# A change to a kernel

A Trainium2 kernel in Tile for eight cores. Each change is traced through the code before it is run; then its result is given, and at the end why.

## The inputs

From the reference program:

~~~python
D_MODEL = 1024
BATCH = 1
SEQ = 256
DEPTH = 2
CHUNK = 64
Q_BLOCK = 128
EPS = 1e-6
GLA_HEADS = 4
GLA_DK = 64
GLA_DV = 128
GLA_RANK = 16
GLA_TAU = 16.0
DSA_HEADS = 4
DSA_HD = 128
IDX_HEADS = 8
IDX_HD = 64
TOPK_MAX = 256
DIFF_HEADS = 4
DIFF_HD = 64
BR_W = 512
N_BRANCH = 3
SIZES = [
    GLA_HEADS * GLA_DK, GLA_HEADS * GLA_DK, GLA_HEADS * GLA_DV, GLA_RANK, BR_W,
    DSA_HEADS * DSA_HD, DSA_HEADS * DSA_HD, DSA_HEADS * DSA_HD,
    IDX_HEADS * IDX_HD, IDX_HD, IDX_HEADS, BR_W,
    DIFF_HEADS * 2 * DIFF_HD, DIFF_HEADS * 2 * DIFF_HD, DIFF_HEADS * 2 * DIFF_HD, BR_W,
    N_BRANCH * D_MODEL,
]
N_IN = int(sum(SIZES))
SPLIT_AT = [int(s) for s in np.cumsum(SIZES)[:-1]]
kernel_name = "hybrid_gla_dsa_diff_chunk_causal"
F32 = jnp.float32
_drawn_inputs = setup_float32
def setup_float32(seed: int = 0) -> dict:
    key = jax.random.key(0)
    ks = jax.random.split(key, 16)
    nrm = jax.random.normal
    L = DEPTH
    return {
        "x": nrm(ks[0], (BATCH, SEQ, D_MODEL), F32),
        "norm_g": 1.0 + 0.02 * nrm(ks[1], (L, D_MODEL), F32),
        "w_in": nrm(ks[2], (L, D_MODEL, N_IN), F32) * D_MODEL ** -0.5,
        "gla_wa2": nrm(ks[3], (L, GLA_RANK, GLA_HEADS * GLA_DK), F32) * GLA_RANK ** -0.5,
        "gla_ba": 1.0 + 0.1 * nrm(ks[4], (L, GLA_HEADS * GLA_DK), F32),
        "gla_norm_g": 1.0 + 0.02 * nrm(ks[5], (L, GLA_DV), F32),
        "dsa_qn_g": 1.0 + 0.02 * nrm(ks[6], (L, DSA_HD), F32),
        "dsa_kn_g": 1.0 + 0.02 * nrm(ks[7], (L, DSA_HD), F32),
        "diff_qn_g": 1.0 + 0.02 * nrm(ks[8], (L, DIFF_HD), F32),
        "diff_kn_g": 1.0 + 0.02 * nrm(ks[9], (L, DIFF_HD), F32),
        "diff_lq1": 0.1 * nrm(ks[10], (L, DIFF_HD), F32),
        "diff_lk1": 0.1 * nrm(ks[11], (L, DIFF_HD), F32),
        "diff_lq2": 0.1 * nrm(ks[12], (L, DIFF_HD), F32),
        "diff_lk2": 0.1 * nrm(ks[13], (L, DIFF_HD), F32),
        "w_br": nrm(ks[14], (L, N_BRANCH, BR_W, D_MODEL), F32) * BR_W ** -0.5,
        "w_out": nrm(ks[15], (L, D_MODEL, D_MODEL), F32) * D_MODEL ** -0.5,
    }
def setup_float32(seed=0):
    import zlib
    import numpy as np
    out = dict(_drawn_inputs(seed))
    spreads = {}
    factors = {'gla_norm_g': 5.429,
     'dsa_qn_g': 8.0,
     'dsa_kn_g': 8.0,
     'diff_qn_g': 6.161,
     'diff_kn_g': 6.248,
     'diff_lq1': 3.288,
     'diff_lk1': 4.727,
     'diff_lq2': 8.0,
     'diff_lk2': 8.0}
    for name, (base, spread) in spreads.items():
        noise = np.random.default_rng([zlib.crc32(name.encode()), seed]).standard_normal(out[name].shape)
        drawn = base * np.exp(spread * noise) if base else spread * noise
        out[name] = __import__('jax').numpy.asarray(drawn.astype(out[name].dtype))
    for name, factor in factors.items():
        out[name] = (out[name] * factor).astype(out[name].dtype)
    return out
def setup_inputs():
    return {k: jnp.asarray(v).astype(jnp.bfloat16) for k, v in setup_float32(0).items()}
~~~

## The kernel

This version passes the check below.

~~~python
import math
import numpy as np
from concourse import mybir
import concourse.bass as bass
from concourse.replica_groups import get_cc_xor_peer_info
F32 = mybir.dt.float32
F16 = mybir.dt.float16
BF = mybir.dt.bfloat16
ALU = mybir.AluOpType
AF = mybir.ActivationFunctionType
AX = mybir.AxisListType
NEG = -1.0e30
EPS = 1e-6
G8 = [list(range(8))]
DEPTH_LD = 3
W0 = 5
W1 = 7
def input_shard_spec():
    return {}
def _consts():
    eye = np.eye(128, dtype=np.float32)
    sel = np.zeros((128, 2, 32), np.float32)
    for r in range(8):
        for p in range(16):
            for t in range(2):
                sel[r * 16 + p, t, t * 16 + p] = 1.0
    cf = sel.reshape(128, 64)
    later = np.zeros((2, 128, 6, 128), np.float32)
    dead = np.zeros((2, 1, 2, 2, 128), np.float32)
    tok = np.arange(256)
    for s in range(2):
        for n in range(2):
            end = 64 * (2 * s + n + 1)
            full = (tok[:, None] > tok[None, :]) & (tok[:, None] < end)
            for i, (a, b) in enumerate(((0, 0), (1, 0), (1, 1))):
                later[s, :, n * 3 + i, :] = full[128 * a:128 * a + 128, 128 * b:128 * b + 128] / 16.0
            dead[s, 0, n] = np.where(tok < end, 0.0, -30000.0).reshape(2, 128)
    import ml_dtypes
    bfnp = ml_dtypes.bfloat16
    vis_a = np.zeros((2, 128, 256), np.float32)
    for s in range(2):
        for q in range(128):
            vis_a[s, q, 64 * (2 * s + q // 64 + 1):] = NEG
    vis_i = np.zeros((8, 32, 256), np.float32)
    for c in range(8):
        for t in range(2):
            for p in range(16):
                vis_i[c, t * 16 + p, 64 * (2 * t + c // 4 + 1):] = NEG
    tab = np.concatenate([later.reshape(2, 128, 768), vis_a, np.stack([cf, cf]),
                          np.stack([np.ones((128, 1)), np.zeros((128, 1))])], axis=2)
    tab = np.concatenate([tab, np.zeros((2, 128, 7))], axis=2)
    return (tab.astype(bfnp), dead.reshape(2, 512).astype(bfnp), vis_i.astype(bfnp), eye.astype(bfnp))
def kernel(tc, ins, outs):
    with tc.manual_schedule():
        _body(tc, ins, outs)
def _body(tc, ins, outs):
    nc = tc.nc
    x, out = ins["x"], outs[0]
    w_in, w_br, w_out = ins["w_in"], ins["w_br"], ins["w_out"]
    POOL = mybir.EngineType.Pool
    tab_np, de_np, vi_np, eye_np = _consts()
    tab_d = nc.inline_tensor(tab_np, name="c_tab")
    de_d = nc.inline_tensor(de_np, name="c_dead")
    vi_d = nc.inline_tensor(vi_np, name="c_visi")
    eye_d = nc.inline_tensor(eye_np, name="c_eye")
    mm = nc.tensor.matmul
    V, A, P, sq = nc.vector, nc.scalar, nc.gpsimd, nc.sync
    with tc.sbuf_pool(name="sb", bufs=1) as sb, tc.sbuf_pool(name="wk", bufs=2) as wk, \
            tc.psum_pool(name="ps", bufs=7) as pp, tc.psum_pool(name="pd", bufs=1) as ppd:
        def T(shape, dt, name):
            return sb.tile(shape, dt, name=name)
        def W(shape, dt, name):
            return wk.tile(shape, dt, name=name)
        def PS(parts, shape, dt=F32):
            n = 1
            for v in shape:
                n *= v
            t = pp.tile([128, 512], F32, name="bank")
            a = t[0:parts, 0:n]
            if len(shape) == 2:
                a = a.rearrange("p (a b) -> p a b", a=shape[0])
            elif len(shape) == 3:
                a = a.rearrange("p (a b c) -> p a b c", a=shape[0], b=shape[1])
            return a
        rows = T([24, 128], BF, "rows")
        A.dma_start(out=rows[0:16, :], in_=ins["norm_g"][:, :].rearrange("l (k p) -> (l k) p", p=128))
        rowl = T([1, 512], BF, "rowl")
        for i, nm in enumerate(("diff_lq1", "diff_lq2", "diff_lk1", "diff_lk2")):
            A.dma_start(out=rowl[0:1, 128 * i:128 * i + 128].rearrange("a (l d) -> a l d", l=2),
                        in_=ins[nm][:, :].rearrange("(a l) d -> a l d", a=1))
        identb = T([128, 128], BF, "identb")
        sq.dma_start(out=identb[:], in_=eye_d[:, :])
        xt = [T([128, 1024], BF, f"x{t}") for t in range(2)]
        for t in range(2):
            sq.dma_start(out=xt[t][:], in_=x[0, t * 128:(t + 1) * 128, :])
        A.preload_act_table_set("natural_log_exp_and_others")
        wrm = T([128, 512], BF, "wrm")
        V.memset(wrm[:], 0.5)
        wps = ppd.tile([128, 512], F32, name="wps")
        def warm(n, w=512):
            for _ in range(n):
                mm(wps[:, 0:w], lhsT=wrm[:, 0:128], rhs=wrm[:, 0:w], start=True, stop=True)
        pid = nc.partition_id()
        why = "partition_id() is in range(8)"
        h = nc.s_assert_within(pid >> 1, 0, 3, skip_runtime_bounds_check_because=why)
        s = nc.s_assert_within(pid & 1, 0, 1, skip_runtime_bounds_check_because=why)
        visi = T([32, 256], BF, "visi")
        rowa = T([1, 384], BF, "rowa")
        tab = T([128, 1096], BF, "tab")
        later = tab[:, 0:768].rearrange("p (i q) -> p i q", i=6)
        visa = tab[:, 768:1024]
        sel = T([128, 2, 32], F32, "sel")
        dead = T([1, 4, 128], BF, "dead")
        onesr = T([1, 64], BF, "onesr")
        V.memset(onesr[:], 1.0)
        wa2b = T([16, 2, 64], BF, "wa2b")
        sink = T([1, 64], BF, "sink")
        sinks = {BF: sink, F16: T([1, 64], F16, "sinkh"), F32: T([1, 64], F32, "sinkf")}
        loads, gates_n = [], [0]
        def ld(dst, src, depth=DEPTH_LD):
            if len(loads) >= depth:
                g = loads[-depth]
                n = gates_n[0]
                gates_n[0] += 1
                sq.dma_start(out=sink[0:1, n:n + 1], in_=g)
            sq.dma_start(out=dst, in_=src)
            one = dst
            while len(one.shape) > 2:
                one = one[:, 0]
            loads.append(one[0:1, 0:1])
        widx, wm, wg, wb, wo = [], [], [], [], []
        for l in range(2):
            widx.append(T([128, 8, 152], BF, f"widx{l}"))
            wm.append([T([128, 8, 256], BF, f"wx{l}"), T([128, 8, 320], BF, f"wy{l}"),
                   T([128, 8, 128], BF, f"wz{l}")])
            wg.append([T([128, 8, 128], BF, f"wg{l}_{m}") for m in range(3)])
            wb.append([T([128, 4, 128], BF, f"wb{l}_{m}") for m in range(3)])
            wo.append(T([128, 8, 128], BF, f"wo{l}"))
        def layer_loads(l):
            wv = w_in[l].rearrange("(k p) c -> p k c", p=128)
            q = [(widx[l][:, :, 64:136], wv[:, :, 3600:3672]),
                 (widx[l][:, :, 0:64], wv[:, :, bass.ds(pid * 64 + 3088, 64)]),
                 (widx[l][:, :, 136:152], wv[:, :, 1024:1040])]
            blocks = [(0, 0, 128, h * 128 + 4696 - s * 512), (0, 128, 128, h * 128 + 2064 - s * 512),
                      (1, 0, 64, h * 64 + 256 - s * 256), (1, 64, 128, h * 128 + 512 + s * 528),
                      (1, 192, 128, h * 128 + 5208 + s * 512), (2, 0, 128, h * 128 + 2576 + s * 1096)]
            q += [(wm[l][i][:, :, o:o + n], wv[:, :, bass.ds(c0, n)]) for (i, o, n, c0) in blocks]
            q += [(wg[l][m][:], wv[:, :, bass.ds(pid * 128 + 6232 + m * 1024, 128)]) for m in (1, 0, 2)]
            q += [(wb[l][m][:], w_br[l, m].rearrange("(h p) c -> p h c", p=128)[:, :, bass.ds(pid * 128, 128)])
                  for m in (1, 0, 2)]
            q += [(wo[l][:], w_out[l].rearrange("(k p) c -> p k c", p=128)[:, :, bass.ds(pid * 128, 128)])]
            return q
        q0, q1 = layer_loads(0), layer_loads(1)
        def after(ap, q):
            n = gates_n[0]
            gates_n[0] += 1
            sq.dma_start(out=sinks[ap.dtype][0:1, n:n + 1], in_=ap)
            for dst, src in q:
                sq.dma_start(out=dst, in_=src)
        def small_loads():
            P.dma_start(out=visi[:], in_=vi_d[bass.ds(pid, 1), :, :].rearrange("a q k -> (a q) k"))
            P.dma_start(out=rows[16:18, :], in_=ins["dsa_qn_g"][:, :])
            P.dma_start(out=rows[18:20, :], in_=ins["dsa_kn_g"][:, :])
            for j in range(2):
                P.dma_start(out=rows[20:22, 64 * j:64 * j + 64], in_=ins["diff_qn_g"][:, :])
                P.dma_start(out=rows[22:24, 64 * j:64 * j + 64], in_=ins["diff_kn_g"][:, :])
            P.dma_start(out=rowa[0:1, 0:256].rearrange("a (l d) -> a l d", l=2),
                        in_=ins["gla_norm_g"][:, :].rearrange("(a l) d -> a l d", a=1))
            P.dma_start(out=rowa[0:1, 256:384].rearrange("a (l d) -> a l d", l=2),
                        in_=ins["gla_ba"][:, bass.ds(h * 64, 64)].rearrange("(a l) d -> a l d", a=1))
            P.dma_start(out=wa2b[:], in_=ins["gla_wa2"][:, :, bass.ds(h * 64, 64)].rearrange("l r d -> r l d"))
            P.dma_start(out=dead[:], in_=de_d[bass.ds(s, 1)].rearrange("a (n k) -> a n k", n=4))
            P.dma_start(out=tab[:], in_=tab_d[bass.ds(s, 1)].rearrange("a p k -> (a p) k"))
        R = []
        for l in range(2):
            d = {}
            d["G"] = T([128, 2, 256], F32, f"G{l}")
            d["MB"] = T([128, 2, 256], BF, f"MB{l}")
            d["XT"] = T([128, 4, 2, 128], F16, f"XT{l}")
            d["KY"] = T([128, 4, 448], F16, f"KY{l}")
            d["YA"] = T([128, 8, 2, 128], F16, f"YA{l}")
            d["YB"] = T([128, 8, 1, 128], F16, f"YB{l}")
            d["M"] = T([128, 8, 256], F16, f"M{l}")
            R.append(d)
        hT1 = T([128, 8, 256], F16, "hT1")
        ssr = T([128, 8, 2], F32, "ssr")
        oall = T([128, 2, 8, 128], BF, "oall")
        shared = [t[:] for d in R for t in d.values()] + [hT1[:], ssr[:], oall[:]]
        identf = T([128, 128], F32, "identf")
        identh = T([128, 128], F16, "identh")
        onesb = T([1, 128], BF, "onesb")
        onesf = T([128, 128], F32, "onesf")
        epst = T([128, 1], F32, "epst")
        LI = [0.8 - 0.6 * math.exp(-0.3 * l) for l in range(2)]
        V.memset(onesb[:], 1.0)
        V.memset(onesf[:], 1.0)
        V.memset(epst[:], EPS)
        def rsqrt(o, i, scale, bias=0.0):
            A.activation(o, i, AF.Ln, scale=scale, bias=epst[0:i.shape[0], :])
            A.activation(o, o, AF.Exp, scale=-0.5, bias=bias)
        cols = T([128, 16], F32, "cols")
        gns = T([128, 8], F32, "gns")
        gains = T([128, 4], F32, "gains")
        gown = T([128, 1], F32, "gown")
        bc = T([128, 2, 3, 128], F32, "bc")
        nlam = T([128, 2], F32, "nlam")
        wa2f = T([16, 2, 64], F32, "wa2f")
        for l in range(2):
            V.memset(bc[:, l, 1, :], 1.0 - LI[l])
            V.memset(bc[:, l, 2, :], 1.0)
        gx2 = T([128, 2, 2], F32, "gx2")
        hT0 = T([128, 8, 256], F16, "hT0")
        ss0 = T([128, 2], F32, "ss0")
        with tc.collective(replica_groups=G8, shared_outs=shared, sems=22) as cc:
            sems = list(cc.sems)
            def bcast(dst, src, sem, **kw):
                return cc.remote_dma_broadcast_einops(dst, src, remote_sem=sem, **kw)
            def pair(dst_fn, src_fn, sem):
                for arm in tc.SwitchCoreId([POOL], n=128):
                    pi = get_cc_xor_peer_info(arm.logical, 1, node_id_4=arm.node_id_4)
                    r = arm.logical % 2
                    cc.remote_dma(dst_fn(r), src_fn(r), remote_sem=sem, pid=pi.peer_pid,
                                  routing_id=pi.peer_routing_id, dma_engine_mask=pi.peer_dma_mask)
            small_loads()
            for i, (dst, src) in enumerate(q0[:6]):
                if i < 3:
                    sq.dma_start(out=dst, in_=src)
                else:
                    ld(dst, src)
            warm(W0)
            p = PS(128, [16])
            mm(p, lhsT=rows[0:16, :], rhs=identb[0:16, 0:16], start=True, stop=True)
            V.tensor_copy(cols[:], p)
            banks = [PS(128, [2, 256]) for _ in range(4)]
            for t in range(2):
                for k in range(8):
                    mm(banks[k // 2][:, k % 2, t * 128:t * 128 + 128], lhsT=xt[t][:, k * 128:k * 128 + 128],
                       rhs=identb[:], start=True, stop=True)
            for k in range(8):
                g = cols[:, k:k + 1]
                if k // 2 % 2 == 0:
                    V.tensor_scalar(hT0[:, k, :], banks[k // 2][:, k % 2, :], g, None, op0=ALU.mult)
                else:
                    A.activation(hT0[:, k, :], banks[k // 2][:, k % 2, :], AF.Copy, scale=g)
            V.tensor_copy(identh[:], identb[:])
            V.tensor_copy(identf[:], identb[:])
            V.tensor_copy(gown[:], cols[:, bass.ds(pid + 8, 1)])
            def late_consts():
                V.tensor_copy(sel[:].rearrange("p t q -> p (t q)"), tab[:, 1024:1088])
                V.tensor_copy(wa2f[:], wa2b[:])
                ns = W([128, 1], F32, "ns")
                V.tensor_copy(ns[:], tab[:, 1088:1089])
                p = PS(128, [8])
                mm(p, lhsT=rows[:, :], rhs=identb[0:24, 16:24], start=True, stop=True)
                V.tensor_copy(gns[:], p)
                V.scalar_tensor_tensor(gains[:, 0:2], gns[:, 0:2], 128 ** -0.5, gns[:, 2:4], op0=ALU.mult, op1=ALU.mult)
                V.scalar_tensor_tensor(gains[:, 2:4], gns[:, 4:6], 64 ** -0.5, gns[:, 6:8], op0=ALU.mult, op1=ALU.mult)
                gxt = W([128, 4], F32, "gxt")
                V.tensor_scalar(gxt[:], gains[:], -1.0, ns[:], op0=ALU.add, op1=ALU.mult)
                for i in range(2):
                    V.tensor_scalar(gx2[:, :, i], gxt[:, 2 - 2 * i:4 - 2 * i], 1.0, None, op0=ALU.add)
                p = PS(128, [256])
                mm(p, lhsT=onesb[:], rhs=rowa[:, 0:256], start=True, stop=True)
                A.activation(bc[:, :, 0, :], p.rearrange("p (l c) -> p l c", l=2), AF.Copy)
            lprod = T([1, 256], F32, "lprod")
            lexp, nlam1 = T([1, 4], F32, "lexp"), T([1, 2], F32, "nlam1")
            def lam_sum():
                P.tensor_tensor(lprod[:], rowl[:, 0:256], rowl[:, 256:512], op=ALU.mult)
                lv = lprod[:].rearrange("a (i d) -> a i d", i=4)
                for w in (32, 16, 8, 4, 2, 1):
                    P.tensor_tensor(lv[:, :, 0:w], lv[:, :, 0:w], lv[:, :, w:2 * w], op=ALU.add)
            def lam_exp():
                A.activation(lexp[:], lprod[:].rearrange("a (i d) -> a i d", i=4)[:, :, 0], AF.Exp)
                P.tensor_tensor(nlam1[:], lexp[:, 2:4], lexp[:, 0:2], op=ALU.subtract)
            def lam_out():
                p = PS(128, [2])
                mm(p, lhsT=onesf[0:1, :], rhs=nlam1[:], start=True, stop=True)
                for l in range(2):
                    V.tensor_scalar(nlam[:, l:l + 1], p[:, l:l + 1], -LI[l], None, op0=ALU.add)
            xnT = None
            for l in range(2):
                d = R[l]
                XT, KY = d["XT"], d["KY"]
                hT = hT0 if l == 0 else hT1
                if l == 1:
                    for t in range(2):
                        cc.wait_inc(sems[16 + t], 16, acquire=[hT1[:, :, 128 * t:128 * t + 128]])
                    cc.wait_inc(sems[18], 16, acquire=[ssr[:]])
                pq2 = [PS(128, [128]) for _ in range(2)]
                for t in range(2):
                    for k in range(8):
                        mm(pq2[t], lhsT=widx[l][:, k, 0:128], rhs=hT[:, k, t * 128:t * 128 + 128], start=k == 0, stop=k == 7)
                iq, ik = W([64, 256], F32, "iq"), W([64, 256], F32, "ik")
                for t in range(2):
                    c = slice(128 * t, 128 * t + 128)
                    if t == 1:
                        A.activation(ik[:, c], pq2[t][64:128, :], AF.Copy)
                    else:
                        V.tensor_copy(ik[:, c], pq2[t][64:128, :])
                    A.activation(iq[:, c], pq2[t][0:64, :], AF.Copy)
                piw = PS(128, [2, 24])
                for t in range(2):
                    for k in range(8):
                        mm(piw[:, t, :], lhsT=hT[:, k, t * 128:t * 128 + 128], rhs=widx[l][:, k, 128:152],
                           start=k == 0, stop=k == 7)
                iw = W([128, 2], F32, "iw")
                V.tensor_copy(iw[:], piw[:, :, bass.ds(pid, 1)].rearrange("p t a -> p (t a)"))
                rstd, lnr = W([128, 2], F32, "rstd"), W([128, 2], F32, "lnr")
                rs1 = W([128, 2], F32, "rs1")
                diag = W([128, 2, 128], F32, "diag")
                def rstd_ops():
                    if l == 1:
                        ss = W([128, 2], F32, "ss")
                        V.tensor_reduce(ss[:], ssr[:].rearrange("p r t -> p t r"), axis=AX.X, op=ALU.add)
                    else:
                        ss = ss0
                    A.activation(lnr[:], ss[:], AF.Ln, scale=1.0 / 1024, bias=epst[:])
                    A.activation(rstd[:], lnr[:], AF.Exp, scale=-0.5)
                    for t in range(2):
                        A.activation(diag[:, t, :], identf[:], AF.Copy, scale=rstd[:, t:t + 1])
                if l == 1:
                    rstd_ops()
                prs = [PS(128, [256]) for _ in range(2)]
                Rc = W([128, 2, 256], F32, "Rc")
                for t in range(2):
                    mm(prs[t], lhsT=iq[:, t * 128:t * 128 + 128], rhs=ik[:], start=True, stop=True)
                for t in range(2):
                    V.tensor_scalar(Rc[:, t, :], prs[t], 0.0, iw[:, t:t + 1], op0=ALU.max, op1=ALU.mult)
                bcast(d["G"][:], Rc[:], sems[8 * l], rearrange="R (S p) t f -> S (R p) t f")
                if l == 1:
                    after(Rc[0:1, 1, 0:1], q1[8:12])
                else:
                    after(Rc[0:1, 0, 0:1], q0[6:9])
                    for dst, src in q0[9:12]:
                        ld(dst, src)
                dest = [s * 3, s + 1]
                def proj(wt, t, p=None):
                    n = wt.shape[2]
                    p = PS(128, [n]) if p is None else p
                    for k in range(8):
                        mm(p, lhsT=hT[:, k, t * 128:t * 128 + 128], rhs=wt[:, k, :], start=k == 0, stop=k == 7)
                    return p
                def swap(Kt, sem):
                    pair(lambda r: Kt[:, 0:2] if r == 0 else Kt[:, 2],
                         lambda r: Kt[:, 0:2] if r == 0 else Kt[:, 3], sem)
                xn = W([128, 2, 256], F16, "xn")
                f3 = W([128, 2, 3], F32, "f3")
                xs = W([128, 128], F32, "xs")
                parts = ((0, 64, 1.0), (64, 128, 1.0), (128, 256, 0.5 ** 0.5))
                def x_norm(t, p):
                    for i, (a, b, g) in enumerate(parts):
                        A.activation(xs[:, 0:b - a], p[:, a:b], AF.Square, scale=g, accum_out=f3[:, t, i:i + 1])
                    A.activation(f3[:, t, :], f3[:, t, :], AF.Ln, scale=rs1[:, t:t + 1], bias=epst[:])
                    A.activation(f3[:, t, :], f3[:, t, :], AF.Exp, scale=-0.5, bias=lnr[:, t:t + 1])
                    for i, (a, b, g) in enumerate(parts):
                        A.activation(xn[:, t, a:b], p[:, a:b], AF.Copy, scale=f3[:, t, i:i + 1])
                def x_turn():
                    p = PS(128, [2, 2, 128])
                    for i in range(2):
                        for j, a in enumerate((s, 1 - s)):
                            mm(p[:, i, j, :], lhsT=xn[:, bass.ds(a, 1), 128 * i:128 * i + 128].rearrange("p a c -> p (a c)"),
                               rhs=identh[:], start=True, stop=True)
                    for i in range(2):
                        A.activation(XT[:, bass.ds(s * 2, 2), i, :], p[:, i], AF.Copy, scale=gx2[:, l, i:i + 1])
                prb = PS(128, [256])
                def row_bcast():
                    for t in range(2):
                        mm(prb[:, t * 128:t * 128 + 128], lhsT=onesf[:], rhs=diag[:, t, :], start=True, stop=True)
                if l == 0:
                    lam_sum()
                    warm(3)
                    sqs = W([128, 1024], BF, "sqs")
                    for t in range(2):
                        A.activation(sqs[:], xt[t][:], AF.Square, accum_out=ss0[:, t:t + 1])
                    rstd_ops()
                    lam_exp()
                    px0 = proj(wm[l][0], 0)
                    row_bcast()
                else:
                    row_bcast()
                    px0 = proj(wm[l][0], 0)
                gat = W([128, 2, 16], F32, "gat")
                V.tensor_tensor(gat[:], piw[:, :, 8:24], rstd[:].unsqueeze(2).to_broadcast([128, 2, 16]), op=ALU.mult)
                V.scalar_tensor_tensor(rs1[:], rstd[:], 1.0 / 64, rstd[:], op0=ALU.mult, op1=ALU.mult)
                V.tensor_scalar(lnr[:], lnr[:], -0.5, None, op0=ALU.mult)
                rbc = W([128, 256], F32, "rbc")
                A.activation(rbc[:], prb, AF.Copy)
                if l == 0:
                    late_consts()
                cc.wait_inc(sems[8 * l], 16, acquire=[d["G"][:]])
                psc = PS(32, [256])
                mm(psc, lhsT=identb[0:32, 0:32], rhs=visi[:], start=True, stop=False)
                for t in range(2):
                    mm(psc, lhsT=sel[:, t, :], rhs=d["G"][:, t, :], start=False, stop=t == 1)
                sc = W([32, 256], F32, "sc")
                V.tensor_tensor(sc[:], psc, rbc[0:32, :], op=ALU.mult)
                pga = PS(16, [256])
                for t in range(2):
                    mm(pga[:, t * 128:t * 128 + 128], lhsT=gat[:, t, :], rhs=identf[:], start=True, stop=True)
                ga = W([16, 256], F32, "ga")
                x_norm(0, px0)
                A.activation(ga[:], pga, AF.Copy)
                gs = W([128, 3, 256], F32, "gs")
                sil = W([128, 3, 128], F32, "sil")
                Y = W([128, 3, 128], F16, "Y")
                YT = W([128, 3, 128], F16, "YT")
                pgate, gate_q = {}, [(m, k) for m in (1, 0, 2) for k in range(8)]
                def gate_part(n):
                    for _ in range(min(n, len(gate_q))):
                        m, k = gate_q.pop(0)
                        if k == 0:
                            pgate[m] = PS(128, [256])
                        mm(pgate[m], lhsT=wg[l][m][:, k, :], rhs=hT[:, k, :], start=k == 0, stop=k == 7)
                def gate_act(m):
                    A.activation(gs[:, m, :], gs[:, m, :], AF.Exp, scale=-1.0)
                    V.tensor_scalar(gs[:, m, :], gs[:, m, :], 1.0, None, op0=ALU.add)
                    V.reciprocal(gs[:, m, :], gs[:, m, :])
                m8 = W([32, 8], F32, "m8")
                def topk(a, b):
                    for r in range(a, b):
                        V.max(m8[:], sc[:])
                        V.match_replace(sc[:], m8[:], sc[:], -3.0e38)
                px1 = proj(wm[l][0], 1)
                px = PS(128, [2, 64])
                for t in range(2):
                    mm(px[:, t, :], lhsT=onesb[:], rhs=rowa[:, 256 + 64 * l:320 + 64 * l], start=True, stop=False)
                    mm(px[:, t, :], lhsT=ga[:, t * 128:t * 128 + 128], rhs=wa2f[:, l, :], start=False, stop=True)
                py = [PS(128, [448]) for _ in range(2)]
                for t in range(2):
                    proj(wm[l][1], t, py[t][:, 0:320])
                x_norm(1, px1)
                x_turn()
                swap(XT, sems[8 * l + 1])
                for t in range(2):
                    proj(wm[l][2], t, py[t][:, 320:448])
                    A.activation(KY[:, bass.ds(dest[t], 1), :].rearrange("p a c -> p (a c)"), py[t], AF.Copy, scale=rstd[:, t:t + 1])
                swap(KY, sems[8 * l + 2])
                ax, rl = W([128, 2, 64], F32, "ax"), W([128, 2, 64], F32, "rl")
                A.activation(ax[:], px, AF.Abs)
                A.activation(ax[:], ax[:], AF.Exp, scale=-1.0)
                A.activation(ax[:], ax[:], AF.Ln, bias=1.0)
                A.activation(rl[:], px, AF.Relu, scale=-1.0)
                gate_part(8)
                topk(0, 8)
                mb = W([32, 256], BF, "mb")
                V.tensor_scalar(mb[:], sc[:], -3.0e38, NEG, op0=ALU.not_equal, op1=ALU.mult)
                cc.wait_inc(sems[8 * l + 1], 16, acquire=[XT[:]])
                bcast(d["MB"][:], mb[:], sems[8 * l + 3], repeat="R (t p) f -> S (R p) t f", sizes={"t": 2})
                after(mb[0:1, 0:1], q0[12:16] + q1[0:1] if l == 0 else q1[12:16])
                la = W([128, 2, 64], F16, "la")
                P.tensor_tensor(rl[:], rl[:], ax[:], op=ALU.add)
                P.tensor_scalar(la[:], rl[:], -1.0, None, op0=ALU.mult)
                def gate_pre(m):
                    V.tensor_tensor(gs[:, m, :], pgate[m], rbc[:], op=ALU.mult)
                pg = [PS(128, [256]) for _ in range(2)]
                for c in range(2):
                    mm(pg[c], lhsT=identb[:], rhs=visa, start=True, stop=False)
                    mm(pg[c].rearrange("p (a b) -> p a b", a=2), lhsT=XT[64 * c:64 * c + 64, 2, 0, :],
                       rhs=XT[64 * c:64 * c + 64, 0:2, 0, :], start=False, stop=True)
                pm = PS(128, [256])
                mm(pm.rearrange("p (a b) -> p a b", a=2), lhsT=XT[:, 2, 1, :], rhs=XT[:, 0:2, 1, :], start=True, stop=False)
                nm = W([128, 2], F32, "nm")
                Pd = W([128, 2, 256], F16, "Pd")
                sm = W([128, 2], F32, "sm")
                for c in range(2):
                    V.tensor_reduce(nm[:, c:c + 1], pg[c], axis=AX.X, op=ALU.max, negate=True)
                    A.activation(Pd[:, c, :], pg[c], AF.Exp, bias=nm[:, c:c + 1], accum_out=sm[:, c:c + 1])
                cc.wait_inc(sems[8 * l + 2], 16, acquire=[KY[:]])
                zv = KY[:, 2, 64:448].rearrange("p (m c) -> p m c", m=3)
                pq = PS(64, [128])
                mm(pq, lhsT=KY[:, 2, 0:64], rhs=identh[:], start=True, stop=True)
                gqT = W([64, 128], F16, "gqT")
                V.tensor_scalar(gqT[:], pq, 0.125, None, op0=ALU.mult)
                pl = PS(128, [4, 64])
                for n in range(2):
                    for t in range(2):
                        mm(pl[:, 2 * n + t, :], lhsT=dead[:, 2 * n + t, :], rhs=onesr[:], start=True, stop=False)
                        for i, (a, b) in enumerate(((0, 0), (1, 0), (1, 1))):
                            if b == t:
                                mm(pl[:, 2 * n + t, :], lhsT=later[:, 3 * n + i, :], rhs=la[:, a, :],
                                   start=False, stop=a == 1)
                el = W([128, 4, 64], F32, "el")
                A.activation(el[:], pl, AF.Exp)
                kd = W([128, 4, 64], F16, "kd")
                for n in range(2):
                    P.tensor_tensor(kd[:, 2 * n:2 * n + 2, :], KY[:, 0:2, 0:64], el[:, 2 * n:2 * n + 2, :], op=ALU.mult)
                zb = W([128, 3, 128], F32, "zb")
                P.tensor_tensor(zb[:], zv, bc[:, l], op=ALU.mult)
                A.activation(sil[:], zv, AF.Exp, scale=-1.0)
                A.activation(sil[:], sil[:], AF.Ln, bias=1.0)
                if l == 0:
                    lam_out()
                V.reciprocal(sm[:], sm[:])
                D = W([128, 2, 128], F16, "D")
                V.tensor_scalar(D[:, 0, :], identh[:], sm[:, 0:1], None, op0=ALU.mult)
                V.tensor_scalar(D[:, 1, :], identh[:], sm[:, 1:2], nlam[:, l:l + 1], op0=ALU.mult, op1=ALU.mult)
                cc.wait_inc(sems[8 * l + 3], 16, acquire=[d["MB"][:]])
                mm(pm, lhsT=identb[:], rhs=d["MB"][:, bass.ds(s, 1), :].rearrange("p a k -> p (a k)"), start=False, stop=True)
                nm = W([128, 1], F32, "nmb")
                V.tensor_reduce(nm[:], pm, axis=AX.X, op=ALU.max, negate=True)
                Pb = W([128, 256], F16, "Pb")
                smb = W([128, 1], F32, "smb")
                A.activation(Pb[:], pm, AF.Exp, bias=nm[:], accum_out=smb[:])
                A.activation(sil[:], sil[:], AF.Exp, scale=-1.0)
                pt = PS(128, [2, 128])
                for t in range(2):
                    for c in range(2):
                        mm(pt[:, t, :], lhsT=Pd[:, c, t * 128:t * 128 + 128], rhs=D[:, c, :], start=c == 0, stop=c == 1)
                pu = PS(64, [2, 128])
                for n in range(2):
                    for t in range(2):
                        mm(pu[:, n, :], lhsT=kd[:, 2 * n + t, :], rhs=KY[:, t, 64:192], start=t == 0, stop=t == 1)
                PT = W([128, 2, 128], F16, "PT")
                V.tensor_copy(PT[:], pt)
                Sh = W([64, 2, 128], F16, "Sh")
                V.tensor_copy(Sh[:], pu)
                ptb = PS(128, [2, 128])
                for t in range(2):
                    mm(ptb[:, t, :], lhsT=Pb[:, t * 128:t * 128 + 128], rhs=identh[:], start=True, stop=True)
                po = PS(128, [128])
                for j in range(2):
                    mm(po[64 * j:64 * j + 64, :], lhsT=gqT[:, 64 * j:64 * j + 64], rhs=Sh[:, j, :], start=True, stop=True)
                PTb = W([128, 2, 128], F16, "PTb")
                V.tensor_copy(PTb[:], ptb)
                V.reciprocal(smb[:], smb[:])
                ob = PS(128, [128])
                for t in range(2):
                    mm(ob, lhsT=PTb[:, t, :], rhs=KY[:, t, 320:448], start=t == 0, stop=t == 1)
                o = PS(128, [128])
                for t in range(2):
                    mm(o, lhsT=PT[:, t, :], rhs=KY[:, t, 192:320], start=t == 0, stop=t == 1)
                scr = W([128, 128], F32, "scr")
                sq2 = W([128, 2], F32, "sq2")
                for i, pp_ in enumerate((po, o)):
                    A.activation(scr[:], pp_, AF.Square, accum_out=sq2[:, i:i + 1])
                    rsqrt(sq2[:, i:i + 1], sq2[:, i:i + 1], 1.0 / 128)
                V.tensor_tensor(sil[:], sil[:], zb[:], op=ALU.mult)
                V.scalar_tensor_tensor(Y[:, 1, :], ob, smb[:], sil[:, 2, :], op0=ALU.mult, op1=ALU.mult)
                V.scalar_tensor_tensor(Y[:, 0, :], po, sq2[:, 0:1], sil[:, 0, :], op0=ALU.mult, op1=ALU.mult)
                gate_part(2)
                p = PS(128, [2, 128])
                for i, m in enumerate((1, 0)):
                    mm(p[:, i, :], lhsT=Y[:, m, :], rhs=identh[:], start=True, stop=True)
                A.activation(YT[:, 0:2, :], p, AF.Copy)
                bcast(d["YA"][:], YT[:, 0:2, :], sems[8 * l + 4], repeat="R p m t -> S p R m t")
                V.scalar_tensor_tensor(Y[:, 2, :], o, sq2[:, 1:2], sil[:, 1, :], op0=ALU.mult, op1=ALU.mult)
                p = PS(128, [128])
                mm(p, lhsT=Y[:, 2, :], rhs=identh[:], start=True, stop=True)
                V.tensor_copy(YT[:, 2, :], p)
                gate_part(24)
                for m in (1, 0, 2):
                    gate_pre(m)
                cc.wait_inc(sems[8 * l + 4], 16, acquire=[d["YA"][:]])
                bcast(d["YB"][:], YT[:, 2:3, :], sems[8 * l + 5], repeat="R p m t -> S p R m t")
                for m in (1, 0, 2):
                    gate_act(m)
                if l == 0:
                    after(YT[0:1, 2, 0:1], q1[1:4])
                acc = W([128, 2, 256], F32, "acc")
                for i, m in enumerate((1, 0)):
                    p = PS(128, [256])
                    for hh in range(4):
                        mm(p.rearrange("p (a b) -> p a b", a=2), lhsT=wb[l][m][:, hh, :],
                           rhs=d["YA"][:, 2 * hh:2 * hh + 2, i, :], start=hh == 0, stop=hh == 3)
                    V.tensor_tensor(acc[:, i, :], p, gs[:, m, :], op=ALU.mult)
                V.tensor_tensor(acc[:, 0, :], acc[:, 0, :], acc[:, 1, :], op=ALU.add)
                cc.wait_inc(sems[8 * l + 5], 16, acquire=[d["YB"][:]])
                warm(1)
                p = PS(128, [256])
                for t in range(2):
                    for hh in range(4):
                        mm(p[:, 128 * t:128 * t + 128], lhsT=wb[l][2][:, hh, :], rhs=d["YB"][:, 2 * hh + t, 0, :],
                           start=hh == 0, stop=hh == 3)
                Mo = W([128, 256], F16, "Mo")
                for t in range(2):
                    c = slice(128 * t, 128 * t + 128)
                    V.tensor_tensor(acc[:, 1, c], p[:, c], gs[:, 2, c], op=ALU.mult)
                    V.tensor_tensor(Mo[:, c], acc[:, 0, c], acc[:, 1, c], op=ALU.add)
                    bcast(d["M"][:, :, c], Mo[:, c], sems[8 * l + 6 + t], repeat="R p f -> S p R f")
                if l == 0:
                    after(Mo[0:1, 128:129], q1[4:5])
                pw = [PS(128, [128]) for _ in range(2)]
                if l == 1:
                    for t in range(2):
                        mm(pw[t], lhsT=xnT[:, t * 128:t * 128 + 128], rhs=identf[:], start=True, stop=False)
                warm(W1)
                hs, xnT_, sqx = W([128, 256], F16, "hs"), W([128, 256], F32, "xnT"), W([128, 256], F32, "sqx")
                oo = W([128, 2, 128], BF, "oo")
                for t in range(2):
                    c = slice(128 * t, 128 * t + 128)
                    p = pw[t]
                    cc.wait_inc(sems[8 * l + 6 + t], 16, acquire=[d["M"][:, :, c]])
                    if l == 0:
                        mm(p, lhsT=xt[t][:, bass.ds(pid * 128, 128)], rhs=identb[:], start=True, stop=False)
                        for r in range(8):
                            mm(p, lhsT=wo[l][:, r, :], rhs=d["M"][:, r, c], start=False, stop=r == 7)
                        V.tensor_scalar(hs[:, c], p, gown[:], None, op0=ALU.mult)
                        bcast(hT1[:, :, c], hs[:, c], sems[16 + t], repeat="R p f -> S p R f")
                    else:
                        for r in range(8):
                            mm(p, lhsT=d["M"][:, r, c], rhs=wo[l][:, r, :], start=False, stop=r == 7)
                        V.tensor_copy(oo[:, t, :], p)
                        bcast(oall[:, t], oo[:, t, :], sems[19 + t], repeat="R p c -> S p R c")
                if l == 0:
                    after(hs[0:1, 128:129], q1[5:8])
                    xnT = xnT_
                    p2 = PS(128, [2])
                    for t in range(2):
                        c = slice(128 * t, 128 * t + 128)
                        A.activation(sqx[:, c], pw[t], AF.Square)
                    for t in range(2):
                        c = slice(128 * t, 128 * t + 128)
                        mm(p2[:, t:t + 1], lhsT=sqx[:, c], rhs=onesf[:, 0:1], start=True, stop=True)
                        V.tensor_copy(xnT[:, c], pw[t])
                    sso = W([128, 2], F32, "sso")
                    V.tensor_copy(sso[:], p2)
                    bcast(ssr[:], sso[:], sems[18], repeat="R p t -> S p R t")
                    warm(3)
                else:
                    for t in range(2):
                        cc.wait_inc(sems[19 + t], 16, acquire=[oall[:, t]])
        for t in range(2):
            sq.dma_start(out=out[0, t * 128:(t + 1) * 128, :], in_=oall[:, t, :, :].rearrange("p r c -> p (r c)"))
~~~

## The check

Each version is built for the chip and then run in the instruction-level simulator with its race detector on. The run must end, and the outputs must be finite and agree with the reference within bounds. A version can fail by a data race, a semaphore race, a deadlock, NaN or inf, wrong values, a read of memory that it has not written, or a refusal by the build. The simulator fills memory that was never written with NaN and refuses most reads of bytes that still belong to an earlier tile. Tile gives a tile its slot at its first write; tiles of one tag take their slots in the order in which the code first writes them, while other ready work may be reordered; a deadlock over slots is found when the kernel is built.

## Change 1, to the kernel above

~~~diff
--- before.py
+++ after.py
@@ -33,7 +33,7 @@
             end = 64 * (2 * s + n + 1)
             full = (tok[:, None] > tok[None, :]) & (tok[:, None] < end)
             for i, (a, b) in enumerate(((0, 0), (1, 0), (1, 1))):
-                later[s, :, n * 3 + i, :] = full[128 * a:128 * a + 128, 128 * b:128 * b + 128] / 16.0
+                later[s, :, n * 3 + i, :] = full[128 * a:128 * a + 128, 128 * b:128 * b + 128] / -16.0
             dead[s, 0, n] = np.where(tok < end, 0.0, -30000.0).reshape(2, 128)
     import ml_dtypes
     bfnp = ml_dtypes.bfloat16
@@ -131,8 +131,7 @@
         widx, wm, wg, wb, wo = [], [], [], [], []
         for l in range(2):
             widx.append(T([128, 8, 152], BF, f"widx{l}"))
-            wm.append([T([128, 8, 256], BF, f"wx{l}"), T([128, 8, 320], BF, f"wy{l}"),
-                   T([128, 8, 128], BF, f"wz{l}")])
+            wm.append([T([128, 8, 256], BF, f"wx{l}"), T([128, 8, 448], BF, f"wy{l}")])
             wg.append([T([128, 8, 128], BF, f"wg{l}_{m}") for m in range(3)])
             wb.append([T([128, 4, 128], BF, f"wb{l}_{m}") for m in range(3)])
             wo.append(T([128, 8, 128], BF, f"wo{l}"))
@@ -143,7 +142,7 @@
                  (widx[l][:, :, 136:152], wv[:, :, 1024:1040])]
             blocks = [(0, 0, 128, h * 128 + 4696 - s * 512), (0, 128, 128, h * 128 + 2064 - s * 512),
                       (1, 0, 64, h * 64 + 256 - s * 256), (1, 64, 128, h * 128 + 512 + s * 528),
-                      (1, 192, 128, h * 128 + 5208 + s * 512), (2, 0, 128, h * 128 + 2576 + s * 1096)]
+                      (1, 192, 128, h * 128 + 5208 + s * 512), (1, 320, 128, h * 128 + 2576 + s * 1096)]
             q += [(wm[l][i][:, :, o:o + n], wv[:, :, bass.ds(c0, n)]) for (i, o, n, c0) in blocks]
             q += [(wg[l][m][:], wv[:, :, bass.ds(pid * 128 + 6232 + m * 1024, 128)]) for m in (1, 0, 2)]
             q += [(wb[l][m][:], w_br[l, m].rearrange("(h p) c -> p h c", p=128)[:, :, bass.ds(pid * 128, 128)])
@@ -334,9 +333,9 @@
                     for dst, src in q0[9:12]:
                         ld(dst, src)
                 dest = [s * 3, s + 1]
-                def proj(wt, t, p=None):
+                def proj(wt, t):
                     n = wt.shape[2]
-                    p = PS(128, [n]) if p is None else p
+                    p = PS(128, [n])
                     for k in range(8):
                         mm(p, lhsT=hT[:, k, t * 128:t * 128 + 128], rhs=wt[:, k, :], start=k == 0, stop=k == 7)
                     return p
@@ -413,45 +412,51 @@
                         mm(pgate[m], lhsT=wg[l][m][:, k, :], rhs=hT[:, k, :], start=k == 0, stop=k == 7)
                 def gate_act(m):
                     A.activation(gs[:, m, :], gs[:, m, :], AF.Exp, scale=-1.0)
-                    V.tensor_scalar(gs[:, m, :], gs[:, m, :], 1.0, None, op0=ALU.add)
-                    V.reciprocal(gs[:, m, :], gs[:, m, :])
+                    A.activation(gs[:, m, :], gs[:, m, :], AF.Ln, bias=1.0)
+                    A.activation(gs[:, m, :], gs[:, m, :], AF.Exp, scale=-1.0)
                 m8 = W([32, 8], F32, "m8")
                 def topk(a, b):
                     for r in range(a, b):
                         V.max(m8[:], sc[:])
                         V.match_replace(sc[:], m8[:], sc[:], -3.0e38)
                 px1 = proj(wm[l][0], 1)
+                py0 = proj(wm[l][1], 0)
                 px = PS(128, [2, 64])
                 for t in range(2):
                     mm(px[:, t, :], lhsT=onesb[:], rhs=rowa[:, 256 + 64 * l:320 + 64 * l], start=True, stop=False)
                     mm(px[:, t, :], lhsT=ga[:, t * 128:t * 128 + 128], rhs=wa2f[:, l, :], start=False, stop=True)
-                py = [PS(128, [448]) for _ in range(2)]
-                for t in range(2):
-                    proj(wm[l][1], t, py[t][:, 0:320])
                 x_norm(1, px1)
+                A.activation(KY[:, bass.ds(dest[0], 1), :].rearrange("p a c -> p (a c)"), py0, AF.Copy, scale=rstd[:, 0:1])
                 x_turn()
                 swap(XT, sems[8 * l + 1])
-                for t in range(2):
-                    proj(wm[l][2], t, py[t][:, 320:448])
-                    A.activation(KY[:, bass.ds(dest[t], 1), :].rearrange("p a c -> p (a c)"), py[t], AF.Copy, scale=rstd[:, t:t + 1])
+                py1 = proj(wm[l][1], 1)
+                A.activation(KY[:, bass.ds(dest[1], 1), :].rearrange("p a c -> p (a c)"), py1, AF.Copy, scale=rstd[:, 1:2])
                 swap(KY, sems[8 * l + 2])
-                ax, rl = W([128, 2, 64], F32, "ax"), W([128, 2, 64], F32, "rl")
+                ax, la = W([128, 2, 64], F32, "ax"), W([128, 2, 2, 64], F16, "la")
+                A.activation(la[:, 0], px, AF.Relu, scale=-1.0)
                 A.activation(ax[:], px, AF.Abs)
                 A.activation(ax[:], ax[:], AF.Exp, scale=-1.0)
-                A.activation(ax[:], ax[:], AF.Ln, bias=1.0)
-                A.activation(rl[:], px, AF.Relu, scale=-1.0)
-                gate_part(8)
+                A.activation(la[:, 1], ax[:], AF.Ln, bias=1.0)
+                pl = PS(128, [4, 64])
+                for n in range(2):
+                    for t in range(2):
+                        mm(pl[:, 2 * n + t, :], lhsT=dead[:, 2 * n + t, :], rhs=onesr[:], start=True, stop=False)
+                        for i, (a, b) in enumerate(((0, 0), (1, 0), (1, 1))):
+                            for j in range(2):
+                                if b == t:
+                                    mm(pl[:, 2 * n + t, :], lhsT=later[:, 3 * n + i, :], rhs=la[:, j, a, :],
+                                       start=False, stop=a == 1 and j == 1)
                 topk(0, 8)
                 mb = W([32, 256], BF, "mb")
                 V.tensor_scalar(mb[:], sc[:], -3.0e38, NEG, op0=ALU.not_equal, op1=ALU.mult)
                 cc.wait_inc(sems[8 * l + 1], 16, acquire=[XT[:]])
                 bcast(d["MB"][:], mb[:], sems[8 * l + 3], repeat="R (t p) f -> S (R p) t f", sizes={"t": 2})
                 after(mb[0:1, 0:1], q0[12:16] + q1[0:1] if l == 0 else q1[12:16])
-                la = W([128, 2, 64], F16, "la")
-                P.tensor_tensor(rl[:], rl[:], ax[:], op=ALU.add)
-                P.tensor_scalar(la[:], rl[:], -1.0, None, op0=ALU.mult)
                 def gate_pre(m):
                     V.tensor_tensor(gs[:, m, :], pgate[m], rbc[:], op=ALU.mult)
+                gate_part(8)
+                el = W([128, 4, 64], F32, "el")
+                A.activation(el[:], pl, AF.Exp)
                 pg = [PS(128, [256]) for _ in range(2)]
                 for c in range(2):
                     mm(pg[c], lhsT=identb[:], rhs=visa, start=True, stop=False)
@@ -465,29 +470,23 @@
                 for c in range(2):
                     V.tensor_reduce(nm[:, c:c + 1], pg[c], axis=AX.X, op=ALU.max, negate=True)
                     A.activation(Pd[:, c, :], pg[c], AF.Exp, bias=nm[:, c:c + 1], accum_out=sm[:, c:c + 1])
+                gate_pre(1)
                 cc.wait_inc(sems[8 * l + 2], 16, acquire=[KY[:]])
                 zv = KY[:, 2, 64:448].rearrange("p (m c) -> p m c", m=3)
                 pq = PS(64, [128])
                 mm(pq, lhsT=KY[:, 2, 0:64], rhs=identh[:], start=True, stop=True)
                 gqT = W([64, 128], F16, "gqT")
                 V.tensor_scalar(gqT[:], pq, 0.125, None, op0=ALU.mult)
-                pl = PS(128, [4, 64])
-                for n in range(2):
-                    for t in range(2):
-                        mm(pl[:, 2 * n + t, :], lhsT=dead[:, 2 * n + t, :], rhs=onesr[:], start=True, stop=False)
-                        for i, (a, b) in enumerate(((0, 0), (1, 0), (1, 1))):
-                            if b == t:
-                                mm(pl[:, 2 * n + t, :], lhsT=later[:, 3 * n + i, :], rhs=la[:, a, :],
-                                   start=False, stop=a == 1)
-                el = W([128, 4, 64], F32, "el")
-                A.activation(el[:], pl, AF.Exp)
                 kd = W([128, 4, 64], F16, "kd")
                 for n in range(2):
                     P.tensor_tensor(kd[:, 2 * n:2 * n + 2, :], KY[:, 0:2, 0:64], el[:, 2 * n:2 * n + 2, :], op=ALU.mult)
                 zb = W([128, 3, 128], F32, "zb")
                 P.tensor_tensor(zb[:], zv, bc[:, l], op=ALU.mult)
                 A.activation(sil[:], zv, AF.Exp, scale=-1.0)
-                A.activation(sil[:], sil[:], AF.Ln, bias=1.0)
+                P.tensor_scalar(sil[:], sil[:], 1.0, -1.0, op0=ALU.add, op1=ALU.pow)
+                P.tensor_tensor(sil[:], sil[:], zb[:], op=ALU.mult)
+                gate_act(1)
+                gate_part(4)
                 if l == 0:
                     lam_out()
                 V.reciprocal(sm[:], sm[:])
@@ -501,7 +500,6 @@
                 Pb = W([128, 256], F16, "Pb")
                 smb = W([128, 1], F32, "smb")
                 A.activation(Pb[:], pm, AF.Exp, bias=nm[:], accum_out=smb[:])
-                A.activation(sil[:], sil[:], AF.Exp, scale=-1.0)
                 pt = PS(128, [2, 128])
                 for t in range(2):
                     for c in range(2):
@@ -510,6 +508,7 @@
                 for n in range(2):
                     for t in range(2):
                         mm(pu[:, n, :], lhsT=kd[:, 2 * n + t, :], rhs=KY[:, t, 64:192], start=t == 0, stop=t == 1)
+                gate_part(4)
                 PT = W([128, 2, 128], F16, "PT")
                 V.tensor_copy(PT[:], pt)
                 Sh = W([64, 2, 128], F16, "Sh")
@@ -534,7 +533,6 @@
                 for i, pp_ in enumerate((po, o)):
                     A.activation(scr[:], pp_, AF.Square, accum_out=sq2[:, i:i + 1])
                     rsqrt(sq2[:, i:i + 1], sq2[:, i:i + 1], 1.0 / 128)
-                V.tensor_tensor(sil[:], sil[:], zb[:], op=ALU.mult)
                 V.scalar_tensor_tensor(Y[:, 1, :], ob, smb[:], sil[:, 2, :], op0=ALU.mult, op1=ALU.mult)
                 V.scalar_tensor_tensor(Y[:, 0, :], po, sq2[:, 0:1], sil[:, 0, :], op0=ALU.mult, op1=ALU.mult)
                 gate_part(2)
@@ -548,11 +546,11 @@
                 mm(p, lhsT=Y[:, 2, :], rhs=identh[:], start=True, stop=True)
                 V.tensor_copy(YT[:, 2, :], p)
                 gate_part(24)
-                for m in (1, 0, 2):
+                for m in (0, 2):
                     gate_pre(m)
                 cc.wait_inc(sems[8 * l + 4], 16, acquire=[d["YA"][:]])
                 bcast(d["YB"][:], YT[:, 2:3, :], sems[8 * l + 5], repeat="R p m t -> S p R m t")
-                for m in (1, 0, 2):
+                for m in (0, 2):
                     gate_act(m)
                 if l == 0:
                     after(YT[0:1, 2, 0:1], q1[1:4])
~~~

### Trace

1. The diff, in order.
- `_consts`: `later` divides by -16.0; table `tab`, columns 0:768.
- Weights: `wz{l}` goes; `wy{l}` grows from 320 to 448 columns, and the last block becomes `(1, 320, 128, ...)`.
- `proj` loses its `p` argument.
- `gate_act`: add and reciprocal on V become Ln and Exp on A.
- `py0`, `py1` replace the `py` pair (tag `bank`); the KY copy for t=0 comes before `x_turn`.
- `rl` goes; `la` becomes F16 [128,2,2,64], written by A. `pl` moves before `topk`, with a loop over j.
- `gate_part(8)`, `el` move after the MB broadcast; `gate_pre(1)` comes before the KY wait.
- `sil`: add and pow on P, then multiply on P; the later A Exp and V multiply go. `gate_act(1)`, `gate_part(4)` twice are added.
- The late gate loops run over (0, 2).

2. Weights. Does every column of `wy` get its bytes? Blocks for index 1 cover 0:64, 64:192, 192:320, 320:448. That is 448 columns with no gap. The order in q stays: 0-2 widx, 3-8 wm, 9-11 wg, 12-14 wb, 15 wo. Layer 0 loads 0-5, then `q0[6:9]`, `q0[9:12]`, `q0[12:16]`. Layer 1 loads 0, 1-3, 4, 5-7, 8-11, 12-15. All sixteen are issued once, and `q1[8:12]` is written in the code before `py0`'s projection. The gate in `ld` reads the same `loads[-3]` as before, on `wx`. The bytes of `wy` plus `wz` are unchanged. Closed.

3. `proj(wm[l][1], 0)`. N is 448, the output is 448*4 = 1792 bytes, within a 2 KiB bank and below 512 columns. The result column order was 0:320 from wy and 320:448 from wz; it is the same concatenation. KY has 448 columns, so the copy fits.

4. KY early write. Can it meet the peer's remote write? For s=0, `dest` is [0, 1]; the peer writes slot 2 (`Kt[:, 2]` from its slot 3). For s=1, `dest` is [3, 2]; the peer writes 0:2. Local and remote slots are disjoint. `swap(KY)` still follows both copies, and `swap(XT)` reads only XT. KY is a separate tile for each layer, so layer 1 does not rewrite a buffer of layer 0. Closed by `dest = [s * 3, s + 1]`.

5. The decay term. Old: la = -(relu(-x) + ln(1+exp(-|x|))), times +1/16. New: `la[:, 0]` = relu(-x), `la[:, 1]` = ln(1+exp(-|x|)), both multiplied by -1/16 and summed in PSUM. The value is the same; -1/16 is exact in bf16. Each half is rounded to F16 instead of the sum, an error of the same size. `later` BF with `la` F16 is the operand mix of the old matmul too. Both activations take [128,2,64] in and out, and the `la[:, j, a, :]` slice is [128,64]. The Abs writes `ax` F32 from px, and the Exp uses it in place.

6. `pl` groups. n=0, t=0: dead with start; i=0 (a=0) j=0,1; i=1 (a=1) j=0, then j=1 with stop. t=1: dead with start; i=2 (a=1) j=0, then j=1 with stop. n=1 runs the same way with `later` index 3 to 5. The Trainium skill's PSUM page says a starting matmul clears the written-bits of the whole bank in its quadrants, not the data. Does that damage a neighbour? Each group is finished before the next start, so columns 0:64 keep their data when group 2 starts. No interleaving inside the bank: `gate_part(8)` comes afterwards and uses its own bank. Closed.

7. Who writes `pl`'s operands first? `dead` and `tab` come from `small_loads`, `onesr` from a memset, `la` from A just above. The removed P instructions for `la` have no wait of their own in the code.

8. Gate queue. 24 entries in order m=1, 0, 2. `gate_part(8)` takes m=1, k 0..7. `gate_pre(1)` then reads a complete `pgate[1]`, and it stands after its own definition. `gate_part(4)` takes m=0 k 0..3 (start at k=0, stop not yet), the second takes k 4..7. `gate_part(2)` takes m=2 k 0,1; `gate_part(24)` the remaining six. The late loops take 0 and 2. `gs[:, 1]` is done by `gate_act(1)`, which reads after `gate_pre(1)` wrote. The accumulation of m=0 is split by other matmuls in other banks only.

9. PSUM slots, seven of tag `bank`. Do lives exceed seven, making a cycle? `pgate[1]` was already held over many allocations in the first version, so a slot is reused when free, not strictly in a ring. Around the projections, with old ones still counted: px0, psc and pga have their readers in the code before px1. Then px1, py0, px, x_turn's bank, py1, pl come to six at most, and px1's and py0's readers precede x_turn. At attention: pl until `el`, which precedes pg; then pgate1, pg0, pg1, pm are four, and pq five. `gate_pre(1)` and the Pd Exps stand before pgate0. Then pm, pgate0, and lam_out's p; then pt and pu, with pm read by Pb already. ptb, po, ob, o with pgate0, where pt and pu are read by `PT` and `Sh` before ptb: five. At `gate_part(2)`: pgate0, po, ob, o, pgate2, and then p is six at most, and Y's operations read ob and po before. Last p: pgate0, pgate2, o, the two p's. At most six. Every freeing read stands before the allocation that could need it, so no cycle.

10. Engine cycles. PE reaches `pl` and waits for A's Ln; A waits for px, py1 and x_turn, all earlier on PE. V: `gate_pre(1)` waits for `gate_part(8)`, which needs `wg[l][1]`, loaded by sq after Rc. P: kd needs `el`, which needs `pl`, both of them before the KY wait. P's new sil operations need A's Exp of `zv`, which needs the KY wait and nothing from the later MB wait. MB's broadcast precedes on P and needs only `mb`. No cycle.

11. `P.tensor_scalar(sil[:], sil[:], 1.0, -1.0, op0=ALU.add, op1=ALU.pow)`. sil, zb are SBUF; GpSimd is forbidden only PSUM. Both scalars are immediates. The value is (1+exp(-z))^-1, the sigmoid; the base is above 1, so no NaN, and the next line multiplies by zb as V did. Does a Pool-to-Pool dependency go stale? The same partitions belong to the same Q7 core, and Tile places semaphores. Whether pow is offered on this engine, the Trainium skill does not say; a small risk of a refusal remains. `Y` still reads sil[:, 2], [:, 0], [:, 1].

12. `gate_act` on A: exp(-ln(1+exp(-g))) is the sigmoid. g is a normalised row by a unit-variance weight, so exp(-g) stays finite. Ln and Exp are in the preloaded set, and the old sil used the same chain. `gs` is F32 SBUF, in place.

13. Space: `rl` (512 bytes) goes, `la` grows from 256 to 512 bytes per buffer; a fall.

14. Weighing. No fault is certain. The riskiest new accesses are the early local KY write, closed by `dest = [s * 3, s + 1]`, and the pow on Pool, whose operands are legal but whose op rests on no printed rule. The forecast is a pass, with refusal of pow as the chief remainder.

Verdict before the run: it passes the check (chance of passing: 84 in 100).

### Result

The version was refused by the build.

~~~text
AssertionError: tensor_scalar on nc.gpsimd: op0=add and op1=pow must each be one of bypass, add, subtract, mult, max, min, is_equal, is_gt, is_ge, is_le, is_lt, the Pool engine's TENSOR_SCALAR op set (neuron-cc: NCC_IXCG966 "Instruction engine check failed (Pool)"; a bit-vector op pair is a Vector-engine-only form there, NCC_IBIR766). not_equal and the bit-vector ops run on nc.vector.tensor_scalar; divide, pow, mod and abs_max on neither engine's tensor_scalar
~~~

## Trying a fix

Step 11 named this risk. The message's `op0=add and op1=pow` on `nc.gpsimd` is the new `P.tensor_scalar(sil[:], sil[:], 1.0, -1.0, ...)`; neither engine's tensor_scalar has pow. A repair keeps the legal add on P and takes the inverse with `V.reciprocal`, before P's multiply.

~~~diff
--- before.py
+++ after.py
@@ -484,5 +484,6 @@
                 P.tensor_tensor(zb[:], zv, bc[:, l], op=ALU.mult)
                 A.activation(sil[:], zv, AF.Exp, scale=-1.0)
-                P.tensor_scalar(sil[:], sil[:], 1.0, -1.0, op0=ALU.add, op1=ALU.pow)
+                P.tensor_scalar(sil[:], sil[:], 1.0, None, op0=ALU.add)
+                V.reciprocal(sil[:], sil[:])
                 P.tensor_tensor(sil[:], sil[:], zb[:], op=ALU.mult)
                 gate_act(1)
~~~

The add is in the listed Pool set, and `V.reciprocal` in place on F32 SBUF is a form the first kernel used on `gs`. The new chain A, P, V, P needs only `zv`, `el` and earlier work, so no engine cycle arises, and no tile or PSUM bank is added. What remains is a second fault hidden by the refusal, in the moved `pl` or the split gate groups; steps 6, 8 and 9 hold on recount. Chance of passing: 90 in 100.

The patched version passed the check.

The run confirms that the add on `P` and `V.reciprocal` build, and that the rest of change 1 stands with them in this check; the patched version was not run on a chip. The patch cures the fault: the value is still 1/(1+exp(-z)). It gives up the inverse on `P`, so `V` takes one instruction and `sil` crosses from `P` to `V` and back. No other printed line uses pow.

## Why change 1 failed

The builder tests both ops of a `tensor_scalar` on `nc.gpsimd` against a closed set; one op outside it is enough, whatever the operands, shapes and memory. The rule comes from the message. Before the change, `sil` was formed by the Exp, Ln, Exp chain on `A`, and the one `tensor_scalar` on `P`, which wrote `la`, used mult alone, so nothing there could meet the rule.

On a chip. The build refuses this version, so no program exists and nothing reaches a chip.

The trace in hindsight. Step 11 asked the right question and weighed it too lightly. It tested memory, immediates, the size of the base and the Q7 partitions, found no rule on the op itself, and left "a small risk of a refusal". Step 14 carried that forward as a pass at 84. Not having found a rule was treated as near-permission.

Printed code gave a warning, though not the op list: the one `tensor_scalar` on `P` in the passing kernel uses only mult, and that kernel forms reciprocals with `V.reciprocal` or, in `sil`, by Ln and Exp on `A`. The diff brought in the file's only pow.

Step 9's bound of six banks holds; at the last `p` its list of five is on the safe side, because `o` and the first `p` are read in the code before that allocation. Step 2 has a harmless slip: the gates for `q0[9:12]` do not all read `wx`, since the third reads the destination of `q0[5]`, which lies in `wy`; they read the same elements as before the change. Step 12 misnames the weight's variance: `w_in` is scaled by `D_MODEL ** -0.5`, so it is about the product `g`, not the weight, that has variance near one; its conclusion that exp(-g) stays finite stands.

Steps 6, 8 and 10 decide the moved `pl`, the split gate groups and the engine order, and they hold. Apart from the inverse of `sil`, all of change 1 stands in the patched version, `gate_act(1)` and the multiply by `zb` on `P` included.

To carry over. When a change gives a `tensor_scalar` an ALU op that the kernel has not used on that engine, check each of its two ops against the engine's own op set; an op such as pow that no other line uses on Pool deserves the main share of the doubt, not a remainder.
